# A change to a kernel

A Trainium2 kernel in raw Bass. Each change is traced through the code before it is run; then its result is given, and at the end why.

## The inputs

From the reference program:

~~~python
D_MODEL = 1024
BATCH = 1
SEQ = 512
DEPTH = 2
DEC_BATCH = 8
DEC_SEQ = 1
PAST_LEN = 4096
PAGE_SIZE = 128
N_MIXERS = 2
N_RET_LAYERS = (DEPTH + N_MIXERS - 1) // N_MIXERS
N_GDN_LAYERS = DEPTH // N_MIXERS
RET_HEADS = 4
RET_DK = D_MODEL // RET_HEADS
RET_DV = 2 * RET_DK
RET_IN = 2 * RET_HEADS * RET_DK + 2 * RET_HEADS * RET_DV
RET_CHUNK = 64
ROPE_BASE = 10000.0
GDN_HEADS = 8
GDN_DK = 128
GDN_DV = 128
GDN_QKV = GDN_HEADS * (2 * GDN_DK + GDN_DV)
GDN_IN = GDN_QKV + GDN_HEADS * GDN_DV + 2 * GDN_HEADS
CONV_W = 4
GDN_CHUNK = 64
D_FF = 2816
EPS = 1e-6
kernel_name = 'retention_gdn_macaron_decode_step'
_drawn_inputs = setup_inputs
def setup_inputs(seed: int = 0) -> dict:
    key = jax.random.key(seed)
    ks = jax.random.split(key, 17)
    f32 = jnp.float32
    def nrm(k, shape, scale):
        return jax.random.normal(k, shape, f32) * scale
    x_prompt = nrm(ks[0], (BATCH, SEQ, D_MODEL), 1.0)
    x_sample = nrm(ks[1], (DEC_BATCH, DEC_SEQ, D_MODEL), 1.0)
    state_ret = nrm(ks[2], (N_RET_LAYERS, DEC_BATCH, RET_HEADS, RET_DK, RET_DV), 1.0)
    state_gdn = nrm(ks[3], (N_GDN_LAYERS, DEC_BATCH, GDN_HEADS, GDN_DK, GDN_DV), 0.5)
    state_gdn_conv = nrm(ks[4], (N_GDN_LAYERS, DEC_BATCH, CONV_W - 1, GDN_QKV), 1.0)
    norm_g = 1.0 + nrm(ks[5], (DEPTH, 3, D_MODEL), 0.05)
    ffn_gu = nrm(ks[6], (DEPTH, 2, D_MODEL, 2 * D_FF), D_MODEL ** -0.5)
    ffn_down = nrm(ks[7], (DEPTH, 2, D_FF, D_MODEL), D_FF ** -0.5)
    ret_w_in = nrm(ks[8], (N_RET_LAYERS, D_MODEL, RET_IN), D_MODEL ** -0.5)
    ret_w_out = nrm(ks[9], (N_RET_LAYERS, RET_HEADS * RET_DV, D_MODEL), (RET_HEADS * RET_DV) ** -0.5)
    gdn_w_in = nrm(ks[10], (N_GDN_LAYERS, D_MODEL, GDN_IN), D_MODEL ** -0.5)
    gdn_conv_w = nrm(ks[11], (N_GDN_LAYERS, CONV_W, GDN_QKV), CONV_W ** -0.5)
    gdn_a_log = jnp.log(jax.random.uniform(ks[12], (N_GDN_LAYERS, GDN_HEADS), f32, 1.0, 16.0))
    dt = jnp.exp(jax.random.uniform(ks[13], (N_GDN_LAYERS, GDN_HEADS), f32, math.log(1e-3), math.log(1e-1)))
    gdn_dt_bias = dt + jnp.log(-jnp.expm1(-dt))
    gdn_norm_w = 1.0 + nrm(ks[14], (N_GDN_LAYERS, GDN_DV), 0.05)
    gdn_w_out = nrm(ks[15], (N_GDN_LAYERS, GDN_HEADS * GDN_DV, D_MODEL), (GDN_HEADS * GDN_DV) ** -0.5)
    final_g = 1.0 + nrm(ks[16], (D_MODEL,), 0.05)
    return {'x_prompt': x_prompt, 'x_sample': x_sample, 'state_ret': state_ret, 'state_gdn': state_gdn,
            'state_gdn_conv': state_gdn_conv, 'norm_g': norm_g, 'ffn_gu': ffn_gu, 'ffn_down': ffn_down,
            'ret_w_in': ret_w_in, 'ret_w_out': ret_w_out, 'gdn_w_in': gdn_w_in, 'gdn_conv_w': gdn_conv_w,
            'gdn_a_log': gdn_a_log, 'gdn_dt_bias': gdn_dt_bias, 'gdn_norm_w': gdn_norm_w,
            'gdn_w_out': gdn_w_out, 'final_g': final_g}
def setup_inputs(seed=0):
    import zlib
    import numpy as np
    out = dict(_drawn_inputs(seed))
    spreads = {}
    factors = {'gdn_norm_w': 2.707}
    for name, (base, spread) in spreads.items():
        noise = np.random.default_rng([zlib.crc32(name.encode()), seed]).standard_normal(out[name].shape)
        drawn = base * np.exp(spread * noise) if base else spread * noise
        out[name] = __import__('jax').numpy.asarray(drawn.astype(out[name].dtype))
    for name, factor in factors.items():
        out[name] = (out[name] * factor).astype(out[name].dtype)
    return out
~~~

## The kernel

This version passes the check below. Parts that the changes do not touch are left out, as marked.

~~~python
from contextlib import ExitStack
import concourse.bass as bass
from concourse import mybir
F32 = mybir.dt.float32
F32R = mybir.dt.float32r
ALU = mybir.AluOpType
ACT = mybir.ActivationFunctionType
P = 128
D, SEQ, DEC = 1024, 512, 8
KT = D // P
NTOK = SEQ + DEC
HALF = NTOK // 2
FF = 2816
FT = FF // P
EPS = 1e-6
SLOT = 16 * P
RH, RK, RV = 4, 256, 512
# ... lines 18 to 24 stand in the diff
    def __call__(self, name, turn):
        return turn * len(self.names) + self.names.index(name) + 1
    def did(self, name):
        assert self.names[self.seen % len(self.names)] == name, (name, self.names[self.seen % len(self.names)])
# ... lines 29 to 49 left out
def pairs(before, level, late, samples=None, early={}, norm={}):
    out = []
    for p in range(2):
        both = (2 * p, 2 * p + 1)
        extra = lambda at_: norm.get(at_, "").split() if p or at_[-2:] in (".0", ".1") else []
# ... lines 55 to 86 left out
GDN_T = Steps(" ".join([
# ... lines 88 to 90 left out
    pairs((["0 br kt vt kk", "0 qk mt", "1 br kt vt kk", "0 t1 a1", "1 qk mt"],
           ["0 qk mt", "1 br kt vt kk", "0 t1 a1", "1 qk mt"]), ["b t", "a"], ["u wk", "w o s"],
          early={3: (0,), 5: (2,)}, samples={1: ("r", (), ""), 2: ("", (0, 1), "wr"), 3: ("", (1,), "os"), 4: ("", (2, 3), "wr"), 5: ("", (3,), "os")},
          norm={"s.0": "kk.2 br.2", "w.1": "kt.2", "s.1": "vt.2", "a1.2": each(4, "nnA"), "last level": each(4, "nbA"), "w.2": "hu0", "s.2": "hu1", "w.3": "hu2"}),
    "hu3 hu4", each(4, "nnB"), "hu5 hu6 hu7", each(4, "nbB")]))
GDN_V = Steps(" ".join([
    "uz s0", each(10, "ux", "ca", "cb", "cc", "cd"), "ri rh rl ux10 dq0 ca10 cb10 cc10 cd10 dq1 ux11 dq2 ca11 cb11 cc11 cd11",
    "dq3 dq4 dq5 dq6 dq7",
    pairs((["0 dd n2 L l0 m0 pt qd", "1 dd n2 L l0 m0", "0 a1", "1 pt qd"],
# ... lines 100 to 102 left out
          norm={"W.1": "dd.2 n2.2", "a1.2": "ssA", "level4": "rnA", "level5": "rhA rlA", "last level": "yA0 yA1", "level6": "yzA0 yzA1 loA0 loA1",
                "S.2": "xa0", "W.3": "xa1", "S.3": "xa2"}),
    "xa3 xa4 rnB rhB rlB xa5 xa6 yB0 yzB0 yB1 yzB1 xa7 loB0 yB2 yzB2 loB1 yB3 yzB3 loB2 loB3"]))
GDN_A = Steps(" ".join([
    "ctc", each(4, "si", "sq"), "si4 cse0 sq4 si5 sq5 si6 sq6 si7 sq7 si8 cse1 si9 rt si10 si11 cse2",
    pairs((["0 eb kb d1 kd vb d2 mt", "1 eb kb", "0 t1", "1 d1 kd vb d2 mt"],
           ["0 kb d1 kd vb d2 mt", "1 eb kb", "0 t1", "1 d1 kd vb d2 mt"]), ["b t"], ["u wk", "oc"],
          norm={"oc.0": "eb.2", "d2.2": each(4, "sqA"), "level2": "rtA", "level4": "sz", "wk.2": "hiA0 hiA1"}),
# ... lines 111 to 113 left out
class Phase:
    def __init__(self, kind, slots, units, cols, norm, index):
        self.per_slot, self.per_unit = max(slots, units) // slots, max(slots, units) // units
        self.kind, self.slots, self.units, self.cols, self.norm, self.index = kind, slots, units, cols, norm, index
    def slot_done(self, k):
        return self.part0 + self.per_slot * (k - self.slot0 + 1)
    def unit_done(self, u):
        return self.part0 + self.per_unit * (u - self.unit0 + 1)
def plan():
# ... lines 123 to 135 left out
    for n, ph in enumerate(phases):
        ph.slot0, ph.unit0, ph.part0 = slot, unit, part
        slot, unit = slot + ph.slots, unit + ph.units
        part += max(ph.slots, ph.units)
        ph.next_cols = phases[n + 1].cols if n + 1 < len(phases) else 0
    return phases
def rolled(eng, n, body, peel_first=False):
    start = 0
    if peel_first:
        body(0, n == 1)
        start = 1
    if n - 1 > start:
        with eng.Fori(start, n - 1) as i:
            body(i, False)
    if n - 1 >= start:
        body(n - 1, True)
def build(nc, a, outs):
    with ExitStack() as ctx:
        def sb(name, shape, dt=F32, stack=ctx):
            return stack.enter_context(nc.sbuf_tensor(name, shape, dt))
# ... lines 156 to 161 stand in the diff
        wh = sb("wh", [P, 2, SLOT], F32R)
        wl = sb("wl", [P, 2, SLOT], F32R)
        ident = sb("ident", [P, P])
        ones = sb("ones", [P, P])
        gains = sb("gains", [P, 56])
        gain_rows = sb("gain_rows", [56, P])
        eps = sb("eps", [P, 1])
        ssq = sb("ssq", [P, NTOK])
        sq = sb("sq", [P, 2, NTOK])
        rinv = sb("rinv", [P, NTOK])
        ps = ctx.enter_context(nc.psum_tensor("ps", [P, 8, 512], F32))
# ... lines 173 to 180 left out
        acc_free = sem("acc_free")
        x_high = sem("x_high")
        x_sq = sem("x_sq")
        x_low = sem("x_low")
        x_ssq = sem("x_ssq")
        ssq_sum = sem("ssq_sum")
        ssq_root = sem("ssq_root")
        ssq_inv = sem("ssq_inv")
# ... lines 189 to 197 left out
        act_held, pool_held = sem("act_held"), sem("pool_held")
# ... lines 199 to 212 left out
        g_stored = [sem(f"g_stored{n}") for n in range(RING)]
        gs_stored = sem("gs_stored")
        eps_set = sem("eps_set")
# ... lines 216 to 221 stand in the diff
            return ap.rearrange("p (h o) -> p h o", o=1).broadcast_to([P, ap.shape[1], P])
        def every(ap):
            return ap.rearrange("p (o n) -> p o n", o=1).broadcast_to([P, GG, P])
# ... lines 225 to 234 left out
        def by_head(bank, n=P):
            return ps[:, bank, 0:GG * n].rearrange("p (h n) -> p h n", h=GG)
        with ExitStack() as st:
            xin = sb("xin", [P, 4, D], stack=st)
            xin_s = sb("xin_s", [DEC, D], stack=st)
        with ExitStack() as st:
# ... lines 241 to 268 left out
        with ExitStack() as st:
# ... lines 270 to 304 left out
            with ExitStack() as sc:
# ... lines 306 to 313 left out
            with ExitStack() as sc:
                names = "d1 d2 eb kb kd vb m mt t1 la lb u".split()
# ... lines 316 to 320 left out
        def weighed(b):
            return (sq[:, 0, 0:RV], sq[:, 1, 0:RV], ssq[:, 0:RV], spare[:] if b < RING else osum[:])[b % RING]
        def value_bank(b):
            return b if b < RING else 4 + b % 2
        wt = ssq[:, 0:GG * DEC].rearrange("p (h b) -> p h b", h=GG)
        dg = [sq[:, n, 0:GG * P].rearrange("p (h n) -> p h n", h=GG) for n in range(2)]
        ut, negup, biglo = (gcon[:, n * P:(n + 1) * P] for n in range(3))
# ... lines 328 to 337 stand in the diff
            hl = sb("hl", [P, FT, NTOK], F32R, stack=st)
        block = ctx.enter_context(nc.Block())
        @block.sync
        def _(sp):
            sp.dma_start(ident[:], a["c_ident"]).then_inc(consts, 16)
            sp.dma_start(gain_rows[0:48, :], a["norm_g"].rearrange("l n (t p) -> (l n t) p", p=P)).then_inc(consts, 16)
            sp.dma_start(gain_rows[48:56, :], a["final_g"].rearrange("(t p) -> t p", p=P)).then_inc(consts, 16)
            sp.dma_start(xin[:], a["x_prompt"].rearrange("b (c p) d -> p (b c) d", p=P)).then_inc(x_landed, 16)
            sp.dma_start(xin_s[:], a["x_sample"].rearrange("b s d -> (b s) d")).then_inc(x_landed, 16)
            def tiles(s, t0, n, cols=P):
                return raw[:, s, t0 * P:t0 * P + n * cols].rearrange("p (t c) -> p t c", c=cols)
            def ret_body(ph, h):
# ... lines 350 to 353 left out
                for j in range(RET_SLOTS):
                    s, k = j % 2, ph.slot0 + RET_SLOTS * h + j
                    sp.wait_ge(w_low, k - 1)
                    if j < 6:
                        for t in (0, 4):
                            sp.dma_start(tiles(s, 2 * t, 4, 2 * P), wi[:, t:t + 4, bass.ds(starts[j], 2 * P)]).then_inc(w_landed[s], 16)
                    else:
                        for t in (0, 2):
                            src = wo[bass.ds(h, 1), :, t:t + 2, (j - 6) * 4 * P:(j - 5) * 4 * P]
                            sp.dma_start(tiles(s, 4 * t, 2, 4 * P), src.rearrange("h p t n -> p (h t) n")).then_inc(w_landed[s], 16)
            def gdn_body(ph, g):
                wi = a["gdn_w_in"][0].rearrange("(t p) n -> p t n", p=P)
                wo = a["gdn_w_out"][0].rearrange("(g t p) n -> g p t n", p=P, t=GG)
                for j in range(GDN_SLOTS):
                    s, k = j % 2, ph.slot0 + GDN_SLOTS * g + j
                    sp.wait_ge(w_low, k - 1)
                    if j < 8:
                        c = (j // 2) * D + g * GG * P + (j % 2) * 2 * P
                        for t in (0, 4):
                            sp.dma_start(tiles(s, 2 * t, 4, 2 * P), wi[:, t:t + 4, c:c + 2 * P]).then_inc(w_landed[s], 16)
                    else:
                        for t in (0, 2):
                            sp.dma_start(tiles(s, 4 * t, 2, 4 * P), wo[g, :, t:t + 2, (j - 8) * 4 * P:(j - 7) * 4 * P])\
                                .then_inc(w_landed[s], 16)
            for ph in phases:
# ... lines 379 to 382 left out
                if ph.kind == "ret":
                    with sp.Fori(0, RH) as h:
                        ret_body(ph, h)
                    continue
                def body(i, last):
                    for s in range(2):
                        k = ph.slot0 + 2 * i + s
                        if not isinstance(k, int) or k >= 2:
                            sp.wait_ge(w_low, k - 1)
                        if ph.kind == "gate_up":
                            w = a["ffn_gu"][ph.index // 2, ph.index % 2].rearrange("(t p) n -> p t n", p=P)
                            c = (2 * i + s) * P
                            sp.dma_start(tiles(s, 0, KT), w[:, :, bass.ds(c, P)]).then_inc(w_landed[s], 16)
                            sp.dma_start(tiles(s, KT, KT), w[:, :, bass.ds(c + FF, P)]).then_inc(w_landed[s], 16)
                        if ph.kind == "down":
                            w = a["ffn_down"][ph.index // 2, ph.index % 2].rearrange("(s t p) n -> p s t n", s=2, p=P)
# ... lines 399 to 410 stand in the diff
            nc.gpsimd.memset(eps[:], EPS).then_inc(ones_set, 1)
            def sum_squares(m):
                if m:
                    pool.wait_ge(ssq_sum, m)
                for t in range(KT):
                    pool.wait_ge(x_sq, KT * m + t + 1)
                    if t == 0:
                        nc.gpsimd.tensor_copy(ssq[:], sq[:, t % 2, :]).then_inc(x_ssq, 1)
                    else:
                        pool.wait_ge(x_ssq, KT * m + t)
                        nc.gpsimd.tensor_tensor(ssq[:], ssq[:], sq[:, t % 2, :], ALU.add).then_inc(x_ssq, 1)
            ret_in = a["state_ret"][0].rearrange("b h (p t) e -> b h p t e", t=2)
            ret_new = outs[5][0].rearrange("b h (p t) e -> b h p t e", t=2)
            ret_last = outs[2][0, 0].rearrange("h (p t) e -> h p t e", t=2)
            def ret_body(ph, h):
                def state(dram, b):
                    return dram[b, bass.ds(h, 1)].rearrange("h p t e -> p (h t) e")
                first = isinstance(h, int) and h == 0
# ... lines 429 to 431 left out
                pool.sem_inc(pool_held, 1)
                pool.dma_start(head_c[:], a["c_head"][bass.ds(h, 1)].rearrange("h p n -> (h p) n")).then_inc(head_landed, 16)
                for b in range(RING):
# ... lines 435 to 437 left out
                    pool.sem_inc(pool_held, 1)
                    pool.dma_start(s_ring[:, b], state(ret_in, b)).then_inc(s_landed[b], 16)
                def store(b):
                    pool.wait_ge(ret_v, RET_V(f"w{b}", h))
                    pool.sem_inc(pool_held, 1)
                    pool.dma_start(state(ret_new, b), s_ring[:, b % RING]).then_inc(s_stored[b % RING], 16)
                for e in range(4):
# ... lines 445 to 448 left out
                    if e == 0:
                        if not first:
                            pool.wait_ge(ret_t, RET_T("n", h - 1))
                        pool.sem_inc(pool_held, 1)
# ... lines 453 to 456 left out
                for c in range(RING):
                    pool.wait_ge(s_stored[c], 32 * h + 16)
                    pool.wait_ge(ret_v, RET_V(f"d{c}", h))
                    pool.sem_inc(pool_held, 1)
                    pool.dma_start(s_ring[:, c], state(ret_in, c + RING)).then_inc(s_landed[c], 16)
                pool.wait_ge(ret_a, RET_A("s1", h))
                pool.sem_inc(pool_held, 1)
                pool.dma_start(ret_last[bass.ds(h, 1)].rearrange("h p t e -> p (h t) e"), s_out[:]).then_inc(s_out_stored, 16)
# ... lines 465 to 481 left out
            def gdn_body(ph, g):
# ... lines 483 to 486 left out
                pool.wait_ge(parts_done, ph.part0 + GDN_UNITS * g)
# ... lines 488 to 496 left out
                pool.dma_start(cols(outs[4][0, 0]), c_out[0:3]).then_inc(c_stored, 16)
                for b in range(DEC):
                    pool.dma_start(cols(outs[7][0, b]), c_out[4 + 4 * b:7 + 4 * b]).then_inc(c_stored, 16)
                add = lambda o, i0, i1, op: nc.gpsimd.tensor_tensor(o, i0, i1, op)
                for p in range(2):
# ... lines 502 to 528 left out
                    for b in range(GC * p, GC * p + GC):
                        pool.wait_ge(gdn_v, V(f"sn{b}", g))
                        pool.dma_start(state(outs[6], b), g_ring[:, b % RING]).then_inc(g_stored[b % RING], 16)
# ... lines 532 to 541 left out
                pool.dma_start(outs[3][0, 0, h0:h0 + GG].rearrange("h p e -> p h e"), gs[:]).then_inc(gs_stored, 16)
# ... lines 543 to 568 left out
        def _(pe):
            pe.wait_ge(consts, 48)
            nc.tensor.transpose(ps[:, 7, 0:56], gain_rows[:, :], ident[0:56, 0:56]).then_inc(gains_turned, 1)
            pe.wait_ge(x_landed, 32)
            for t in range(KT):
                if t >= 2:
                    pe.wait_ge(acc_free, t - 1)
# ... lines 576 to 580 left out
                nc.tensor.transpose(ps[:, b + 1, 0:DEC], xin_s[:, t * P:(t + 1) * P],
                                    ident[0:DEC, 0:DEC]).then_inc(parts_done, 1)
# ... lines 583 to 592 left out
            def norm_sum(m):
                pe.wait_ge(x_ssq, KT * (m + 1))
                if m == 0:
                    pe.wait_ge(ones_set, 2)
                    pe.wait_ge(gains_ready, 1)
                for h in range(2):
                    m_ = nc.tensor.matmul(ps[:, 6 + h, 0:HALF], ones[:], ssq[:, h * HALF:(h + 1) * HALF],
                                          start=True, stop=True)
                m_.then_inc(ssq_sum, 1)
# ... lines 602 to 785 left out
            def gdn_body(ph, g):
# ... lines 787 to 900 left out
                for p in range(2):
# ... lines 902 to 949 left out
                    if p == 0:
                        pe.wait_ge(acc_free, ph.unit0 + GDN_UNITS * g + 15)
# ... lines 952 to 956 left out
                    if p:
                        pe.wait_ge(acc_free, ph.unit0 + GDN_UNITS * g + 16)
# ... lines 959 to 1038 left out
                            m_.then_inc(parts_done, 1)
                for n in range(2, KT):
                    pe.wait_ge(acc_free, ph.unit0 + GDN_UNITS * g + 16 + n - 1)
# ... lines 1042 to 1047 stand in the diff
                    gdn_pre(ph)
                    for g in range(2):
                        gdn_body(ph, g)
# ... lines 1051 to 1054 left out
                if ph.kind == "gate_up":
                    def body(i, last):
                        for s in range(2):
                            k = ph.slot0 + 2 * i + s
                            pe.wait_ge(w_low, k + 1)
                            if isinstance(i, int) and i == 0 and s == 0:
                                for t in range(KT):
                                    if t == (3 if ph.index else KT - 1):
                                        norm_sum(ph.norm)
                                    pe.wait_ge(x_low, KT * ph.norm + t + 1)
                                    for g in range(2):
                                        if t == 0 and ph.index:
                                            pe.wait_ge(acc_free, ph.unit0 + g - 1)
                                        m_ = products(g, s, 1, g * KT * P + t * P, P, xh, xl, t, t == 0, t == KT - 1)
# ... lines 1069 to 1071 left out
                            for g in range(2):
                                u = ph.unit0 + 2 * (2 * i + s) + g
                                pe.wait_ge(acc_free, u - 1)
                                m_ = products(g, s, KT, g * KT * P, P, xh, xl, 0, True, True)
                                m_.then_inc(parts_done, 1)
                    rolled(pe, ph.slots // 2, body, True)
                if ph.kind == "down":
                    pe.wait_ge(h_low, FT * (ph.index + 1))
                    def body(i, last):
                        for q in range(2):
                            u = ph.unit0 + 2 * i + q
# ... lines 1083 to 1101 stand in the diff
                act.wait_ge(w_landed[s], 16 * (k - s) + 32)
                if not isinstance(k, int) or k >= 2:
                    act.wait_ge(parts_done, ph.slot_done(k - 2) if done is None else done)
                nc.scalar.activation(wh[:, s, 0:cols], raw[:, s, 0:cols], ACT.Copy).then_inc(w_high, 1)
            def scaled(m, t, q, initial=True):
                if initial:
                    act.wait_ge(acc_free, t + 1)
                nc.scalar.activation(xh[:, t, :], x[:, t, :], ACT.Copy, scale=gains[:, KT * m + t:KT * m + t + 1]).then_inc(x_high, 1)
                if m or t >= 2:
                    act.wait_ge(x_ssq, KT * m + t - 1)
                nc.scalar.activation(sq[:, q, :], x[:, t, :], ACT.Square).then_inc(x_sq, 1)
            def root_of(m):
                act.wait_ge(ssq_sum, m + 1)
                nc.scalar.activation(halves(rinv[:]), ps[:, 6:8, 0:HALF], ACT.Sqrt, scale=1.0 / D,
                                     bias=eps[:, 0:1]).then_inc(ssq_root, 1)
# ... lines 1117 to 1121 left out
            def ret_body(ph, h, last):
                def split_next(j):
                    if not (last and j == RET_SLOTS - 1 and not ph.next_cols):
                        cols = ph.next_cols if last and j == RET_SLOTS - 1 else ph.cols
                        split(ph, ph.slot0 + RET_SLOTS * h + j + 1, (j + 1) % 2, cols,
                              ph.part0 + RET_UNITS * h + RET_SLOT_DONE[j])
                first = isinstance(h, int) and h == 0
                for j in range(4):
                    split_next(j)
                    if first and j == 0:
                        root_of(ph.norm - 1)
                def decay(b):
                    act.wait_ge(s_landed[b % RING], 32 * h + 16 * (b // RING) + 16)
                    nc.scalar.activation(s_ring[:, b % RING], s_ring[:, b % RING], ACT.Copy, scale=head_c[:, SEQ + 4:SEQ + 5])\
# ... lines 1136 to 1139 left out
                for c in range(4):
                    act.wait_ge(ret_t, RET_T(f"v{c}", h))
                    nc.scalar.activation(vtok[:, c, :], ps[:, 4 + c, :], ACT.Copy).then_inc(ret_a, RET_A.did(f"v{c}"))
# ... lines 1143 to 1145 left out
                nc.scalar.activation(vst[0:DEC, :], ps[0:DEC, 7, :], ACT.Copy).then_inc(ret_a, RET_A.did("vs"))
                for e in range(4):
                    act.wait_ge(ret_t, RET_T(f"o{e}", h))
                    nc.scalar.activation(ro[:, e, :], ps[:, 4 + e, :], ACT.Copy).then_inc(ret_a, RET_A.did(f"o{e}"))
# ... lines 1150 to 1155 left out
                for t in range(2):
                    act.wait_ge(ret_t, RET_T(f"s{t}", h))
                    nc.scalar.activation(s_out[:, t, :], ps[:, 4 + t, :], ACT.Copy).then_inc(ret_a, RET_A.did(f"s{t}"))
# ... lines 1159 to 1161 left out
                for g in range(4):
# ... lines 1163 to 1168 left out
                    act.wait_ge(acc_free, ph.unit0 + RET_UNITS * h + 8 + g + 1)
# ... lines 1170 to 1173 left out
                    nc.scalar.activation(yh[:, g, 0:SEQ], ro[:, g, :], ACT.Copy).then_inc(ret_a, RET_A.did(f"hi{g}"))
                    if g % 2 == 1:
                        split_next(5 + g // 2)
                for n in range(KT):
                    if n == 3:
                        split_next(7)
                    if last:
                        act.wait_ge(acc_free, ph.unit0 + RET_UNITS * h + 12 + n + 1)
# ... lines 1182 to 1194 left out
            def gdn_body(ph, g, last):
# ... lines 1196 to 1204 left out
                nc.scalar.activation(c_old[:], ps[:, 6, 0:12 * 3 * DEC], ACT.Copy).then_inc(gdn_a, A.did("ctc"))
                for n in range(12):
# ... lines 1207 to 1214 left out
                    if n in (4, 8, 11):
# ... lines 1216 to 1219 left out
                        nc.scalar.activation(c_out[:, y_, :], ps[0:TAIL, 7, :], ACT.Copy).then_inc(gdn_a, A.did(f"cse{y_}"))
                    if n < 8:
                        if n == 0:
                            act.wait_ge(x_ssq, KT * ph.norm)
# ... lines 1224 to 1238 left out
                for p in range(2):
                    both = [(2 * p + x_, 4 - 4 * x_, chain[x_]) for x_ in range(2)]
                    def copy(dst, bank, name, f_=ACT.Copy):
                        nc.scalar.activation(dst, by_head(bank), f_).then_inc(gdn_a, A.did(name))
# ... lines 1243 to 1252 left out
                    def decays_and_rows(c, bb, ch):
                        act.wait_ge(gdn_p, Q(f"n1.{c}", g))
                        nc.scalar.activation(ch["d1"][:], ch["d1"][:], ACT.Exp, scale=-1.0).then_inc(gdn_a, A.did(f"d1.{c}"))
# ... lines 1256 to 1263 left out
                    def middle(l, c, bb, ch):
                        t_(f"t{l}.{c}")
                        nc.scalar.activation(blocks(flat(ch["t1"]), l, 1), blocks(ps[:, bb + 3, :], l, 1), ACT.Copy).then_inc(gdn_a, A.did(f"t{l}.{c}"))
# ... lines 1267 to 1281 left out
                    for l in range(1, LV + 1):
# ... lines 1283 to 1294 left out
                        if p and l == 4:
                            act.wait_ge(acc_free, ph.unit0 + GDN_UNITS * g + 16)
                            nc.scalar.activation(gz[:], gz[:], ACT.Silu).then_inc(gdn_a, A.did("sz"))
                    for c, bb, ch in both:
# ... lines 1299 to 1302 left out
                        if c == 2:
                            for n in range(2):
                                v(f"yzA{n}")
                                both_ = slice(2 * n, 2 * n + 2)
                                nc.scalar.activation(gyh[:, both_, part["A"]], gq[:, both_, part["A"]], ACT.Copy).then_inc(gdn_a, A.did(f"hiA{n}"))
                    for c, bb, ch in both:
                        t_(f"o.{c}")
                        nc.scalar.activation(gq[:, :, c * P:(c + 1) * P], by_head(bb + 1), ACT.Copy).then_inc(gdn_a, A.did(f"oc.{c}"))
# ... lines 1311 to 1319 left out
                for h in range(GG):
                    v(f"yzB{h}")
                    nc.scalar.activation(gyh[:, h, part["B"]], gq[:, h, part["B"]], ACT.Copy).then_inc(gdn_a, A.did(f"hiB{h}"))
                for n in range(KT):
                    if n == 3:
                        split_next(9)
# ... lines 1326 to 1331 stand in the diff
                    for g in range(2):
                        gdn_body(ph, g, g == 1)
                if ph.kind == "ret":
# ... lines 1335 to 1338 left out
                if ph.kind == "gate_up":
                    def body(i, last):
                        for s in range(2):
# ... lines 1342 to 1344 left out
                            if isinstance(i, int) and i == 0 and s == 0:
                                root_of(ph.norm)
                            j = 2 * i + s
                            n = FT * ph.index + j
                            act.wait_ge(acc_free, ph.unit0 + 2 * j + 1)
                            nc.scalar.activation(gate[:], gate[:], ACT.Silu).then_inc(gate_ready, 1)
                            act.wait_ge(h_ready, n + 1)
                            act.sem_inc(act_held, 1)
                            nc.scalar.activation(hh[:, j, :], up[:], ACT.Copy).then_inc(h_high, 1)
                    rolled(act, ph.slots // 2, body, True)
                if ph.kind == "down":
                    def body(i, last):
                        for q in range(2):
                            for s in range(2):
                                k = ph.slot0 + 4 * i + 2 * q + s
                                cols = ph.next_cols if last and q == 1 and s == 1 else ph.cols
# ... lines 1361 to 1379 stand in the diff
                dve.wait_ge(w_high, k + 1)
                nc.vector.tensor_tensor(wl[:, s, 0:cols], raw[:, s, 0:cols], wh[:, s, 0:cols].bitcast(F32),
                                        ALU.subtract).then_inc(w_low, 1)
            def scaled_low(m, t):
                dve.wait_ge(x_high, KT * m + t + 1)
                nc.vector.scalar_tensor_tensor(xl[:, t, :], x[:, t, :], gains[:, bass.ds(KT * m + t, 1)],
                                               xh[:, t, :].bitcast(F32), ALU.mult, ALU.subtract).then_inc(x_low, 1)
            dve.wait_ge(gains_turned, 1)
            nc.vector.tensor_copy(gains[:], ps[:, 7, 0:56]).then_inc(gains_ready, 1)
            dve.wait_ge(gains_ready, 1)
            for t in range(KT):
# ... lines 1391 to 1394 left out
                m_.then_inc(acc_free, 1)
                if t == 1:
                    split(phases[0], 0, 0, SLOT)
                if t:
                    scaled_low(0, t - 1)
            scaled_low(0, KT - 1)
            def ret_body(ph, h, last):
# ... lines 1402 to 1405 left out
                def arrived(j):
                    dve.wait_ge(parts_done, ph.part0 + RET_UNITS * h + j + 1)
                def freed(j):
                    dve.wait_ge(acc_free, ph.unit0 + RET_UNITS * h + j + 1)
                first = isinstance(h, int) and h == 0
                V, A, T = RET_V, RET_A, RET_T
                for j, (dst, scale, name) in enumerate(((rq, 1.0, "q"), (rk, RET_SCALE, "k"))):
                    split_next(j)
                    if first and j == 0:
                        dve.wait_ge(ssq_root, ph.norm)
                        nc.vector.reciprocal(rinv[:], rinv[:]).then_inc(ssq_inv, 1)
                        dve.wait_ge(ssq_inv, ph.norm)
                        dve.wait_ge(ret_consts, 48)
                        nc.vector.tensor_tensor(cosr[:], cosr[:], rinv[:], ALU.mult).then_inc(ret_tables, 1)
                        nc.vector.tensor_tensor(sinr[:], sinr[:], rinv[:], ALU.mult).then_inc(ret_tables, 1)
# ... lines 1421 to 1427 left out
                    mul(rot[:, 0, :], 0, sinr).then_inc(acc_free, 1)
                    arrived(2 * j + 1)
                    mul(rot[:, 1, :], 1, sinr)
                    mul(dst[:, 1, :], 1, cosr).then_inc(acc_free, 1)
# ... lines 1432 to 1434 left out
                for e in range(4):
# ... lines 1436 to 1438 left out
                    nc.vector.tensor_tensor(halves(rv[:, e, :]), pair(e), halves(rinv[:]), ALU.mult).then_inc(acc_free, 1)
# ... lines 1440 to 1484 left out
                nc.vector.reciprocal(rinv_o[:], rinv_o[:]).then_inc(ret_v, V.did("ro"))
# ... lines 1486 to 1493 left out
                for g in range(4):
                    dve.wait_ge(ret_v, V("ro", h))
                    nc.vector.tensor_tensor(ro[:, g, :], ro[:, g, :], rinv_o[:], ALU.mult).then_inc(ret_v, V.did(f"on{g}"))
                    if g == 3:
# ... lines 1498 to 1502 left out
                        nc.vector.reciprocal(rinv_s[:], rinv_s[:]).then_inc(ret_v, V.did("rs"))
# ... lines 1504 to 1510 left out
                    nc.vector.tensor_tensor(halves(rg[:, g, :]), pair(g), halves(rinv[:]), ALU.mult).then_inc(acc_free, 1)
# ... lines 1512 to 1525 left out
                for n in range(KT):
                    arrived(12 + n)
                    xt = halves(x[:, n, :])
                    nc.vector.tensor_tensor(xt, pair(n), xt, ALU.add).then_inc(acc_free, 1)
# ... lines 1530 to 1537 left out
            def gdn_pre(ph):
# ... lines 1539 to 1544 left out
                dve.wait_ge(ssq_root, ph.norm)
                nc.vector.reciprocal(rinv[:], rinv[:]).then_inc(ssq_inv, 1)
                dve.wait_ge(ssq_inv, ph.norm)
# ... lines 1548 to 1581 left out
                    did(nc.vector.tensor_scalar(y_, y_, 0.0, None, ALU.max), "sp")
# ... lines 1583 to 1605 left out
            def gdn_body(ph, g, last):
# ... lines 1607 to 1672 left out
                def gate_unit(n):
                    dve.wait_ge(parts_done, ph.part0 + GDN_UNITS * g + 12 + n + 1)
                    nc.vector.tensor_tensor(halves(gz[:, n, :]), pair(n), halves(rinv[:]), ALU.mult).then_inc(acc_free, 1)
# ... lines 1676 to 1831 left out
                for n in range(KT):
                    dve.wait_ge(parts_done, ph.part0 + GDN_UNITS * g + 16 + n + 1)
                    xt = x[:, n, part["B"]]
                    nc.vector.tensor_tensor(xt, ps[:, 7 - 4 * (n % 2), 0:NTOK - 2 * P], xt, ALU.add).then_inc(acc_free, 1)
                    if n == 3:
                        split_next(9)
                    if last:
                        scaled_low(ph.norm, n)
            def mixer_stored(index):
                if index == 1:
                    for n in range(RING):
                        dve.wait_ge(s_stored[n], 32 * RH)
                    dve.wait_ge(s_out_stored, 16 * RH)
                if index == 3:
# ... lines 1846 to 1851 stand in the diff
                    for g in range(2):
                        gdn_body(ph, g, g == 1)
                if ph.kind == "ret":
# ... lines 1855 to 1858 left out
                if ph.kind == "gate_up":
                    def body(i, last):
                        for s in range(2):
# ... lines 1862 to 1864 left out
                            if isinstance(i, int) and i == 0 and s == 0:
                                dve.wait_ge(ssq_root, ph.norm + 1)
                                nc.vector.reciprocal(rinv[:], rinv[:]).then_inc(ssq_inv, 1)
                                dve.wait_ge(ssq_inv, ph.norm + 1)
# ... lines 1869 to 1871 left out
                            if not isinstance(n, int) or n > 0:
                                dve.wait_ge(h_low, n)
                            for g, t_ in ((0, gate), (1, up)):
                                dve.wait_ge(parts_done, ph.unit_done(ph.unit0 + 2 * j + g))
                                nc.vector.tensor_tensor(halves(t_[:]), pair(g), halves(rinv[:]), ALU.mult).then_inc(acc_free, 1)
                            dve.wait_ge(gate_ready, n + 1)
                            dve.wait_ge(acc_free, ph.unit0 + 2 * j + 2)
                            nc.vector.tensor_tensor(up[:], up[:], gate[:], ALU.mult).then_inc(h_ready, 1)
                            dve.wait_ge(h_high, n + 1)
                            nc.vector.tensor_tensor(hl[:, j, :], up[:], hh[:, j, :].bitcast(F32), ALU.subtract).then_inc(h_low, 1)
                    rolled(dve, ph.slots // 2, body, True)
                if ph.kind == "down":
                    def body(i, last):
                        for q in range(2):
# ... lines 1886 to 1889 left out
                                    split(ph, k + 1, (s + 1) % 2, cols)
                            t = 2 * i + q
                            dve.wait_ge(parts_done, ph.unit_done(ph.unit0 + t))
# ... lines 1893 to 1906 stand in the diff
         ((1, 1, 8, 128, 128), 'float32'), ((1, 1, 3, 3072), 'float32'), ((1, 8, 4, 256, 512), 'float32'),
         ((1, 8, 8, 128, 128), 'float32'), ((1, 8, 3, 3072), 'float32')]
def tables():
# ... lines 1910 to 1943 left out
def kernel(**inputs):
# ... lines 1945 to 1955 left out
    outs = []
    for i, (shape, dtype) in enumerate(_OUTS):
        outs.append(nc.dram_tensor(f"out_{i}_dram", shape, _mybir.dt.from_np(_np.dtype(dtype)), kind="ExternalOutput").ap())
# ... lines 1959 to 1961 left out
~~~

## The check

Each version is built for the chip and then run in the instruction-level simulator with its race detector on. The run must end, and the outputs must be finite and agree with the reference within bounds. A version can fail by a data race, a semaphore race, a deadlock, NaN or inf, wrong values, a read of memory that it has not written, or a refusal by the build. The simulator fills memory that was never written with NaN and refuses most reads of bytes that still belong to an earlier tile. The race detector takes semaphore waits and drains, with what follows from them, as order. Queue order serves between TensorE's matmuls and transposes, except in the row-tile case below; on another engine it does not order a compute instruction's write after an earlier compute instruction's read, whatever the distance. It also counts as data races, when nothing orders them, two engines on one PSUM bank and 32-partition quadrant, reads included; two matmuls from different row tiles of one tiling mode into one bank and quadrant; and two Pool instructions in which different Q7 cores both read or both write the same 16 partitions, the cores being counted from each operand's start partition. A wait on an engine's compute instruction covers its earlier compute instructions. Most reads of SBUF or PSUM bytes last written under another tensor's name are refused, padding included.

## Change 1, to the kernel above

~~~diff
--- before.py
+++ after.py
@@ -18,7 +18,6 @@
 RET_SCALE = RK ** -0.5
 RING = 4
 LOW = 32
-Y_PARTS = ((0, 4), (4, 6), (6, 8))
 class Steps:
     def __init__(self, names):
         self.names, self.seen = names.split(), 0
@@ -156,6 +155,9 @@
         def sem(name):
             return ctx.enter_context(nc.semaphore(name))
         x = sb("x", [P, KT, NTOK])
+        with ExitStack() as st:
+            y_tok = sb("y_tok", [P, 4, D], stack=st)
+            y_new = sb("y_new", [DEC, D], stack=st)
         xh = sb("xh", [P, KT, NTOK], F32R)
         xl = sb("xl", [P, KT, NTOK], F32R)
         raw = sb("raw", [P, 2, SLOT])
@@ -216,6 +218,7 @@
         rst_zero = sem("rst_zero")
         softplus_ready = sem("softplus_ready")
         y_ready, y_turned, y_out = sem("y_ready"), sem("y_turned"), sem("y_out")
+        y_roots, y_inv, y_by_v, y_by_a = sem("y_roots"), sem("y_inv"), sem("y_by_v"), sem("y_by_a")
         y_stored = sem("y_stored")
         phases = plan()
         def heads(ap):
@@ -328,10 +331,6 @@
         levels = [gcon[:, (3 + n) * P:(4 + n) * P] for n in range(7)]
         smask = gcon[:, 10 * P:10 * P + DEC]
         with ExitStack() as st:
-            yy = sb("yy", [P, KT, NTOK], stack=st)
-            y_tok = sb("y_tok", [P, 4, D], stack=st)
-            y_new = sb("y_new", [DEC, D], stack=st)
-        with ExitStack() as st:
             gate = sb("gate", [P, NTOK], stack=st)
             up = sb("up", [P, NTOK], stack=st)
             hh = sb("hh", [P, FT, NTOK], F32R, stack=st)
@@ -399,12 +398,12 @@
                             sp.dma_start(tiles(s, 0, 6), w[:, s, 0:6, bass.ds(i * P, P)]).then_inc(w_landed[s], 16)
                             sp.dma_start(tiles(s, 6, 5), w[:, s, 6:11, bass.ds(i * P, P)]).then_inc(w_landed[s], 16)
                 rolled(sp, ph.slots // 2, body, ph.slot0 == 0)
-            for t0, t1 in Y_PARTS:
-                sp.wait_ge(y_out, 2 * t1)
-                for c in range(4):
-                    sp.dma_start(outs[0][0, c * P:(c + 1) * P, t0 * P:t1 * P], y_tok[:, c, t0 * P:t1 * P]).then_inc(y_stored, 16)
+            for c, (done, n) in enumerate(((y_by_v, 1), (y_by_a, 1), (y_by_v, 2), (y_by_v, 3))):
+                sp.wait_ge(done, n)
+                sp.dma_start(outs[0][0, c * P:(c + 1) * P, :], y_tok[:, c, :]).then_inc(y_stored, 16)
+            sp.wait_ge(y_by_a, 2)
             sp.dma_start(outs[1].rearrange("b s d -> (b s) d"), y_new[:]).then_inc(y_stored, 16)
-            sp.wait_ge(y_stored, 16 * (4 * len(Y_PARTS) + 1))
+            sp.wait_ge(y_stored, 16 * 5)
         @block.gpsimd
         def _(pool):
             nc.gpsimd.memset(ones[:], 1.0).then_inc(ones_set, 1)
@@ -1042,6 +1041,14 @@
                     for t in range(GG):
                         m_ = out_part(n, "B", t)
                     m_.then_inc(parts_done, 1)
+            def turn_y(t, q):
+                pe.wait_ge(y_ready, t + 1)
+                if not isinstance(t, int) or t >= 2:
+                    pe.wait_ge(y_out, 2 * t - 2)
+                part_ = (gate, up)[q]
+                for c in range(4):
+                    nc.tensor.transpose(ps[:, 4 + q, c * P:(c + 1) * P], part_[:, c * P:(c + 1) * P], ident[:])
+                nc.tensor.transpose(ps[0:DEC, 6 + q, 0:P], part_[:, SEQ:NTOK], ident[:]).then_inc(y_turned, 1)
             for ph in phases:
                 if ph.kind == "gdn":
                     first_units(ph, False)
@@ -1083,19 +1090,18 @@
                             pe.wait_ge(acc_free, u - 1)
                             for s in range(2):
                                 k = ph.slot0 + 4 * i + 2 * q + s
+                                if s and ph.norm == 6 and not (isinstance(i, int) and i == 0 and q == 0):
+                                    turn_y(2 * i + q - 1, 1 - q)
                                 pe.wait_ge(w_low, k + 1)
                                 m_ = products(q, s, 11, 0, P, hh, hl, 11 * s, s == 0, s == 1)
                                 m_.then_inc(parts_done, 1)
-                    rolled(pe, ph.units // 2, body)
-            norm_sum(6)
-            for t in range(KT):
-                pe.wait_ge(y_ready, t + 1)
-                if t >= 2:
-                    pe.wait_ge(y_out, 2 * t - 2)
-                b = 2 * (t % 2)
-                for c in range(4):
-                    nc.tensor.transpose(ps[:, b, c * P:(c + 1) * P], yy[:, t, c * P:(c + 1) * P], ident[:])
-                nc.tensor.transpose(ps[0:DEC, b + 1, 0:P], yy[:, t, SEQ:NTOK], ident[:]).then_inc(y_turned, 1)
+                    rolled(pe, ph.units // 2, body, ph.norm == 6)
+            turn_y(KT - 1, 1)
+            pe.wait_ge(x_ssq, KT * 7)
+            pe.wait_ge(y_out, 2 * KT - 2)
+            for c in range(4):
+                nc.tensor.matmul(ps[:, 4, c:c + 1], ssq[:, c * P:(c + 1) * P], ones[:, 0:1], start=True, stop=True)
+            nc.tensor.matmul(ps[0:DEC, 4, 4:5], ssq[:, SEQ:NTOK], ones[:, 0:1], start=True, stop=True).then_inc(ssq_sum, 1)
         @block.scalar
         def _(act):
             def split(ph, k, s, cols, done=None):
@@ -1326,6 +1332,12 @@
                     if last:
                         act.wait_ge(acc_free, ph.unit0 + GDN_UNITS * g + 16 + n + 1)
                         scaled(ph.norm, n, n % 2, False)
+            def y_copied(t, q):
+                act.wait_ge(y_turned, t + 1)
+                act.sem_inc(act_held, 1)
+                nc.scalar.activation(y_tok[:, :, bass.ds(t * P, P)], by_head(4 + q), ACT.Copy).then_inc(y_out, 1)
+                act.sem_inc(act_held, 1)
+                nc.scalar.activation(y_new[:, bass.ds(t * P, P)], ps[0:DEC, 6 + q, 0:P], ACT.Copy).then_inc(y_out, 1)
             for ph in phases:
                 if ph.kind == "gdn":
                     root_of(ph.norm - 1)
@@ -1361,19 +1373,24 @@
                                 if cols:
                                     split(ph, k + 1, (s + 1) % 2, cols)
                             t = 2 * i + q
+                            if ph.norm == 6 and not (isinstance(t, int) and t == 0):
+                                y_copied(t - 1, 1 - q)
                             act.wait_ge(acc_free, ph.unit0 + t + 1)
-                            act.sem_inc(act_held, 1)
-                            nc.scalar.activation(xh[:, t, :], x[:, t, :], ACT.Copy,
-                                                 scale=gains[:, bass.ds(KT * ph.norm + t, 1)]).then_inc(x_high, 1)
+                            if ph.norm < 6:
+                                act.sem_inc(act_held, 1)
+                                nc.scalar.activation(xh[:, t, :], x[:, t, :], ACT.Copy,
+                                                     scale=gains[:, bass.ds(KT * ph.norm + t, 1)]).then_inc(x_high, 1)
                             act.wait_ge(x_ssq, KT * ph.norm + t - 1)
                             act.sem_inc(act_held, 1)
                             nc.scalar.activation(sq[:, q, :], x[:, t, :], ACT.Square).then_inc(x_sq, 1)
-                    rolled(act, ph.units // 2, body)
-            root_of(6)
-            for t in range(KT):
-                act.wait_ge(y_turned, t + 1)
-                nc.scalar.activation(y_tok[:, :, t * P:(t + 1) * P], by_head(2 * (t % 2)), ACT.Copy).then_inc(y_out, 1)
-                nc.scalar.activation(y_new[:, t * P:(t + 1) * P], ps[0:DEC, 2 * (t % 2) + 1, 0:P], ACT.Copy).then_inc(y_out, 1)
+                    rolled(act, ph.units // 2, body, ph.norm == 6)
+            y_copied(KT - 1, 1)
+            act.wait_ge(ssq_sum, 7)
+            nc.scalar.activation(rinv[:, 0:4], ps[:, 4, 0:4], ACT.Sqrt, scale=1.0 / D, bias=eps[:, 0:1]).then_inc(y_roots, 1)
+            nc.scalar.activation(rinv[0:DEC, 4:5], ps[0:DEC, 4, 4:5], ACT.Sqrt, scale=1.0 / D, bias=eps[0:DEC, 0:1]).then_inc(y_roots, 1)
+            act.wait_ge(y_inv, 2)
+            nc.scalar.activation(y_tok[:, 1, :], y_tok[:, 1, :], ACT.Copy, scale=rinv[:, 1:2]).then_inc(y_by_a, 1)
+            nc.scalar.activation(y_new[:], y_new[:], ACT.Copy, scale=rinv[0:DEC, 4:5]).then_inc(y_by_a, 1)
         @block.vector
         def _(dve):
             def split(ph, k, s, cols):
@@ -1846,6 +1863,10 @@
                     for n in range(RING):
                         dve.wait_ge(g_stored[n], 64)
                     dve.wait_ge(gs_stored, 32)
+            def y_scaled(t, q):
+                if not isinstance(t, int) or t >= 2:
+                    dve.wait_ge(y_turned, t - 1)
+                nc.vector.tensor_scalar((gate, up)[q][:], x[:, t, :], gains[:, bass.ds(6 * KT + t, 1)], None, ALU.mult).then_inc(y_ready, 1)
             for ph in phases:
                 if ph.kind == "gdn":
                     gdn_pre(ph)
@@ -1893,14 +1914,19 @@
                             xt = halves(x[:, t, :])
                             m_ = nc.vector.scalar_tensor_tensor(xt, pair(q), 0.5, xt, ALU.mult, ALU.add)
                             m_.then_inc(acc_free, 1)
-                            scaled_low(ph.norm, t)
-                    rolled(dve, ph.units // 2, body)
-            dve.wait_ge(ssq_root, 7)
-            nc.vector.reciprocal(rinv[:], rinv[:]).then_inc(ssq_inv, 1)
-            dve.wait_ge(ssq_inv, 7)
-            for t in range(KT):
-                nc.vector.scalar_tensor_tensor(yy[:, t, :], x[:, t, :], gains[:, 6 * KT + t:6 * KT + t + 1], rinv[:], ALU.mult, ALU.mult)\
-                    .then_inc(y_ready, 1)
+                            if ph.norm < 6:
+                                scaled_low(ph.norm, t)
+                            else:
+                                dve.wait_ge(acc_free, ph.unit_done(ph.unit0 + t) - ph.part0 + ph.unit0)
+                                y_scaled(t, q)
+                    rolled(dve, ph.units // 2, body, ph.norm == 6)
+            dve.wait_ge(y_roots, 2)
+            nc.vector.reciprocal(rinv[:, 0:4], rinv[:, 0:4]).then_inc(y_inv, 1)
+            nc.vector.reciprocal(rinv[0:DEC, 4:5], rinv[0:DEC, 4:5]).then_inc(y_inv, 1)
+            dve.wait_ge(y_inv, 2)
+            dve.wait_ge(y_out, 2 * KT)
+            for c in (0, 2, 3):
+                nc.vector.tensor_scalar(y_tok[:, c, :], y_tok[:, c, :], rinv[:, c:c + 1], None, ALU.mult).then_inc(y_by_v, 1)
 _INS = ['x_prompt', 'x_sample', 'state_ret', 'state_gdn', 'state_gdn_conv', 'gdn_w_in', 'gdn_conv_w', 'gdn_a_log',
         'gdn_dt_bias', 'gdn_norm_w', 'gdn_w_out', 'norm_g', 'ffn_gu', 'ffn_down', 'ret_w_in', 'ret_w_out', 'final_g']
 _OUTS = [((1, 512, 1024), 'float32'), ((8, 1, 1024), 'float32'), ((1, 1, 4, 256, 512), 'float32'),
~~~

### Trace

1. Hunks in order:
- `Y_PARTS` goes.
- `y_tok` and `y_new` move to a closed stack after `x`, so `xh` and `xl` lie over them.
- Semaphores `y_roots`, `y_inv`, `y_by_v`, `y_by_a` are added.
- `yy` and the old places of `y_tok` and `y_new` go.
- SP stores four 128-token rows, then `y_new`, and waits 16 * 5.
- PE gains `turn_y` on banks 4 to 7, called inside the last down phase. `norm_sum(6)` becomes five one-column matmuls into bank 4.
- ACT gains `y_copied`, skips `xh` at norm 6, and takes the roots of five columns.
- DVE gains `y_scaled` into `gate` or `up`, skips `scaled_low` at norm 6, adds a wait on `acc_free`, and scales `y_tok` at the end.

2. Placement. `y_tok` takes 4 * 1024 * 4 = 16384 bytes and `y_new` 4096, together 20480. `xh` takes 8 * 520 * 4 = 16640, so the pair covers all of `xh` and 3840 bytes of `xl`. Can a live `xh` be overwritten? The first `y_tok` write is `y_copied(0, 0)`, behind `act.wait_ge(y_turned, t + 1)`. That increment is on a PE transpose issued after every gate_up matmul. The Trainium skill states that MATMULs complete in program order. With `if ph.norm < 6` no later `xh` or `xl` write exists. Closed.

3. Names and first reads. Every `y_tok` column is written by t = 0..7 before `dve.wait_ge(y_out, 2 * KT)` passes at 16. `y_new` is likewise whole: its last copy gives the 16th increment, and ACT's own scaling comes after `y_inv` 2, but does that cover the ACT copies? `ssq_sum` 7 and `y_roots` 2 come after both copies on ACT, and DVE waits on `y_roots`, so `y_inv` 2 covers them. SP waits for the matching `y_by_v` or `y_by_a` value before each store. All stores add up to five DMAs of 16. Closed.

4. `gate` and `up` as staging. The last gate_up trip reads `up` on DVE for `hl`, with `h_low` on that instruction. PE waits `h_low, FT * (ph.index + 1)` before down products, and DVE waits `parts_done` before `y_scaled`, so the write comes after the reads. For t = 2 the wait `y_turned` 1 covers the transposes of `gate`. These operands are fp32 in SBUF. This reuse is ordered.

5. PSUM. Are banks 6 and 7 still being read by `root_of(5)`? DVE takes `ssq_root` in the last gate_up phase before it frees those units, so PE is behind that read. For t = 2 PE waits `y_out` 2, both copies of t = 0. Bank 4 is reused for the sums after `y_out` 14, the copies of t = 6; `turn_y(7, 1)` uses 5 and 7. Each one-column matmul with start=True clears bits and not data, as the Trainium skill's PSUM page says, so the earlier columns survive. The column layout gives token sums on partitions, which is what the per-partition scales need.

6. Counts in the last down phase. DVE loops over `t = 2 * i + q` and indexes `x[:, t, :]` with KT = 8, so there are 8 units and `ph.units // 2` = 4 trips. ACT's slot number is `ph.slot0 + 4 * i + 2 * q + s`, which makes 16 slots. The phase class then gives per_slot = 16 // 16 = 1 and per_unit = 16 // 8 = 2. PE agrees: `m_.then_inc(parts_done, 1)` sits in the s loop, two per unit. So `parts_done` moves by 2 per unit and `acc_free` by 1, since DVE has one `m_.then_inc(acc_free, 1)` per unit.

7. The new DVE wait: `dve.wait_ge(acc_free, ph.unit_done(ph.unit0 + t) - ph.part0 + ph.unit0)`. Here `unit_done(u)` is `self.part0 + self.per_unit * (u - self.unit0 + 1)`. Subtracting part0 and adding unit0 leaves unit0 + 2 * (t + 1). Is that value reached?
- t = 0: wanted unit0 + 2, issued so far unit0 + 1.
- t = 1: wanted unit0 + 4, issued unit0 + 2.
- t = 7: wanted unit0 + 16, issued unit0 + 8.
The intended value would be unit0 + t + 1, the one ACT uses in `act.wait_ge(acc_free, ph.unit0 + t + 1)`.

8. Might `acc_free` run ahead of unit0? ACT's line above needs the count to mean exactly that x tile t is updated. In gate_up, DVE waits `ph.unit0 + 2 * j + 2` right after its own two increments, the same exact base; 22 slots give 44 increments for 44 units. The printed increments of `acc_free` are all on DVE, and PE and ACT only wait on it. At t = 0 no other engine can supply the missing count, and DVE's next increment is in unit 1, behind this wait.

9. Who stalls. DVE sits at trip 0, q = 0, after splitting slots 1 and 2. `y_scaled(0, 0)` is never issued, so `y_ready` stays 0. PE finishes unit 0 and the s = 0 half of unit 1 and then stops in `turn_y(0, 0)` on `y_ready` 1. ACT squares tile 0, splits slots 3 and 4, then waits for `y_turned` 1 in `y_copied(0, 0)`. SP waits on `w_low` for later slots. None can release DVE.

10. Would the rest of the pipeline hold? With a reachable wait, PE at unit 1 needs `y_ready` 1 from DVE unit 0, and ACT issues its split of slot 4 before `y_copied(0, 0)`; slot 4 needs only slot 2 done. That order has no cycle of its own. `peel_first` makes `isinstance(t, int)` true on trip 0, and the last trip has t = 6 and 7 at run-time-free values. No second fault shows here.

11. Weighing. Steps 2 to 5 show no race on an access met before the stall, and the operands look legal. The unreachable count in step 7 is certain on every schedule: DVE would wait for its own later increment at the first unit of the last down phase. The expected result is a hang.

Verdict before the run: it deadlocks (chance of passing: 3 in 100).

### Result

The version deadlocked.

~~~text
DeadlockException: Deadlock detected!
simulate(): machine quiescent with 45 timeline(s) still parked — deadlock:
  core 0 I-11651: parked on SemWait { wait: SyncWait { sync_type: semaphore, id: 163, ant_name: Some("y_ready"), wait_mode: sem_ge_imm, wait_value: Some(1), wait_reg: None }, receive_overhead_ns: 29 }
  core 0 I-11669:
~~~

## Trying a fix

Step 7 found this fault, and step 9 the queue behind it. I-11651 parked on `y_ready` 1 matches PE in `turn_y(0, 0)`, since DVE waits for unit0 + 2 with unit0 + 1 issued. The message is cut at I-11669, so DVE's own line is not shown.

~~~diff
--- before.py
+++ after.py
@@ -1918,5 +1918,5 @@
                                 scaled_low(ph.norm, t)
                             else:
-                                dve.wait_ge(acc_free, ph.unit_done(ph.unit0 + t) - ph.part0 + ph.unit0)
+                                dve.wait_ge(acc_free, ph.unit0 + t + 1)
                                 y_scaled(t, q)
                     rolled(dve, ph.units // 2, body, ph.norm == 6)
~~~

The wait now asks for exactly the increment of the update of tile t, so `y_scaled` reads a finished tile and `y_ready` can rise. The same expression already serves ACT. Everything behind the first unit runs for the first time: bank reuse, `y_out` counts, the final one-column sums and the storage over `xh`. The trace and a recount of those waits show no cycle, so a hidden second fault is the main risk. Chance of passing: 88 in 100.

The patched version passed the check.

The run confirms that the patched wait is reachable and that nothing behind it fails the check; the patched version was not run on a chip. The patch cures the fault and adds no order beyond what the read of `x[:, t, :]` needs. It gives up no overlap and no part of the change. The printed code shows no other place to mend.

## Why change 1 failed

The rule is that an engine waiting for a count that only its own later instructions can raise never goes on; it follows from the code's increments. Before the change, `scaled_low(ph.norm, t)` stood here. Its wait on `x_high` came after ACT's wait for unit0 + t + 1, so DVE read an updated `x` tile without a wait of its own on `acc_free`. A chip would hang too: the Trainium skill's page on debugging hangs lists unsatisfiable semaphore waits as a cause.

The trace in hindsight. Step 7 decided it, with step 8 excluding any other source of `acc_free`; step 9 predicted PE's parked wait on `y_ready`. Steps 6 and 8 rest partly on the left-out body of `plan`: 16 and 22 slots are inferred from the loop indices, and the patched version is consistent with them. Its pass also settles, for the checker, the doubts closed in steps 2 to 5 and 10: the overlay of `y_tok` and `y_new` on `xh` and `xl`, the reuse of `gate` and `up`, the reuse of banks 4 to 7, and the interleaved `turn_y` order.

To carry over. When a change adds a wait whose target comes from a helper, check that the helper counts the same semaphore's increments per unit. Compare the target for the first unit with the increments that can be issued before the wait.
